# A change to a kernel

A Trainium2 kernel in Tile. Each change is traced through the code before it is run; then its result is given, and at the end why.

## The inputs

From the reference program:

~~~python
D_MODEL = 1024
BATCH = 1
SEQ = 1024
DEPTH = 2
NORM_EPS = 1e-6
N_MOD = 6
Q_BLOCK = 128
NEG_INF = -1e30
SSD_HEADS = 16
SSD_HEAD_DIM = 64
SSD_INNER = SSD_HEADS * SSD_HEAD_DIM
SSD_STATE = 128
SSD_GROUPS = 2
SSD_CONV = 4
SSD_CONV_CH = SSD_INNER + 2 * SSD_GROUPS * SSD_STATE
SSD_CHUNK = 128
MLA_HEADS = 8
MLA_Q_RANK = 384
MLA_KV_RANK = 256
MLA_NOPE = 64
MLA_ROPE = 32
MLA_V = 64
ROPE_THETA = 10000.0
GLA_HEADS = 4
GLA_DK = 128
GLA_DV = 256
GLA_GATE_RANK = 16
GLA_GATE_NORM = 16.0
GLA_CHUNK = 64
NSA_HEADS = 8
NSA_GROUPS = 2
NSA_HEAD_DIM = 64
NSA_CMP_BLOCK = 32
NSA_CMP_STRIDE = 16
NSA_CMP_HIDDEN = 256
NSA_SEL_BLOCK = 64
NSA_N_SEL = 16
NSA_WINDOW = 512
NSA_FORCE = 1e4
FFN_HIDDEN = -(-8 * D_MODEL // (3 * 256)) * 256
L0_SIZES = (SSD_INNER, SSD_CONV_CH, SSD_HEADS, MLA_Q_RANK, MLA_KV_RANK, MLA_ROPE)
L0_IN = sum(L0_SIZES)
L0_CAT = SSD_INNER + MLA_HEADS * MLA_V
L1_IN = sum(L1_SIZES)
L1_CAT = GLA_HEADS * GLA_DV + NSA_HEADS * NSA_HEAD_DIM
~~~

The reference program's inputs, by name, type and shape:

~~~text
x: float32 [1, 1024, 1024]
c: float32 [1, 1024]
positions: int32 [1, 1024]
l0_ada_w: float32 [1024, 6144]
l0_ada_b: float32 [6144]
l0_mix_pre_g: float32 [1024]
l0_mix_post_g: float32 [1024]
l0_w_in: float32 [1024, 3248]
l0_conv_w: float32 [4, 1536]
l0_conv_b: float32 [1536]
l0_dt_bias: float32 [16]
l0_a_log: float32 [16]
l0_d_skip: float32 [16]
l0_ssm_norm_g: float32 [1024]
l0_q_a_norm_g: float32 [384]
l0_w_q_b: float32 [384, 768]
l0_kv_a_norm_g: float32 [256]
l0_w_kv_b: float32 [256, 1024]
l0_w_out: float32 [1536, 1024]
l0_ffn_pre_g: float32 [1024]
l0_ffn_post_g: float32 [1024]
l0_w_gate: float32 [1024, 2816]
l0_w_up: float32 [1024, 2816]
l0_w_down: float32 [2816, 1024]
l1_ada_w: float32 [1024, 6144]
l1_ada_b: float32 [6144]
l1_mix_pre_g: float32 [1024]
l1_mix_post_g: float32 [1024]
l1_w_in: float32 [1024, 4392]
l1_w_gk2: float32 [16, 512]
l1_b_gk: float32 [512]
l1_gla_norm_g: float32 [256]
l1_cmp_pos: float32 [32, 64]
l1_cmp_k_w1: float32 [2048, 256]
l1_cmp_k_w2: float32 [256, 64]
l1_cmp_v_w1: float32 [2048, 256]
l1_cmp_v_w2: float32 [256, 64]
l1_w_out: float32 [1536, 1024]
l1_ffn_pre_g: float32 [1024]
l1_ffn_post_g: float32 [1024]
l1_w_gate: float32 [1024, 2816]
l1_w_up: float32 [1024, 2816]
l1_w_down: float32 [2816, 1024]
~~~

## The kernel

This version passes the check below. Parts that the changes do not touch are left out, as marked.

~~~python
import math
from contextlib import ExitStack
from itertools import islice
import numpy as np
import concourse.bass as bass
import concourse.tile as tile
from concourse import mybir
from concourse.masks import make_identity
F32 = mybir.dt.float32
F32R = mybir.dt.float32r
BF16 = mybir.dt.bfloat16
I32 = mybir.dt.int32
# ... lines 13 to 17 left out
P = 128
T = 1024
# ... lines 20 to 36 left out
class Trunk:
    def __init__(self, tc, I, O, dbg=None):
        self.tc, self.nc, self.I, self.O = tc, tc.nc, I, O
# ... lines 40 to 42 left out
        self.bg = []
        self.mod = {}
    def nm(self, s):
        self.n += 1
        return f"{s}_{self.n}"
    def pool(self, es, name, bufs=1, space=None, side=None):
        kw = {}
        if space is not None:
            kw["space"] = space
        if side is not None:
            kw["side"] = side
        if space is None or space is PSUM:
            kw["reuse_waits"] = "tile"
        return es.enter_context(self.tc.tile_pool(name=self.nm(name), bufs=bufs, **kw))
    def t(self, pool, shape, tag, dtype=F32, bufs=None):
        kw = {} if bufs is None else {"bufs": bufs}
        return pool.tile(list(shape), dtype, name=self.nm(tag), tag=tag, **kw)
# ... lines 60 to 73 left out
    def load_raw(self, src, width=1024):
        raw = self.t(self.rawp, [P, 1024], "raw", bufs=2)
        self.nc.sync.dma_start(raw[:, :width], src)
        return raw[:, :width]
    def split_w(self, pool, src, width=1024, tag="w", bufs=None, gains=None):
        nc = self.nc
        self.pump()
        raw = self.load_raw(src, width)
        hi = self.t(pool, [P, width], tag + "hi", F32R, bufs)
        lo = self.t(pool, [P, width], tag + "lo", F32R, bufs)
        if gains is None:
            nc.scalar.activation(hi, raw, AF.Copy)
            nc.vector.tensor_tensor(lo, raw, hi.bitcast(F32), op=ALU.subtract)
        else:
            w = width // len(gains)
            for i, g in enumerate(gains):
                c = slice(i * w, (i + 1) * w)
                nc.scalar.activation(hi[:, c], raw[:, c], AF.Copy, scale=g)
                nc.vector.scalar_tensor_tensor(lo[:, c], raw[:, c], g, hi[:, c].bitcast(F32), op0=ALU.mult,
                                               op1=ALU.subtract)
        return hi, lo
    def split(self, hi, lo, v, eng=None):
        self.nc.scalar.activation(hi, v, AF.Copy)
        (eng or self.nc.vector).tensor_tensor(lo, v, hi.bitcast(F32), op=ALU.subtract)
    def rstd(self, ss, n, inv_d, bufs=8):
# ... lines 99 to 103 left out
    def sumsq(self, x):
        ss = self.t(self.small, [P, 1], "ss", bufs=4)
        self.nc.scalar.activation(self.t(self.ring, [P, D], "junk", BF16, bufs=1), x, AF.Square, accum_out=ss)
# ... lines 107 to 115 left out
    def merge(*streams):
        live = [[0.0, total, gen] for total, gen in streams]
        while live:
            s = min(live, key=lambda v: v[0] / v[1])
            c = next(s[2], None)
# ... lines 121 to 128 left out
    def pump(self):
        while self.bg:
            if next(self.bg[0], self) is not self:
                return
            self.bg.pop(0)
    def drain(self):
        while self.bg:
# ... lines 136 to 140 left out
    def setup(self, es):
        nc, I = self.nc, self.I
        self.const = self.pool(es, "const")
        self.small = self.pool(es, "small")
        self.rawp = self.pool(es, "raw")
        self.dram = self.pool(es, "scratch", space=DRAM)
# ... lines 147 to 172 left out
    def setup_gains(self):
        nc, I, c = self.nc, self.I, self.const
        self.adab = []
        self.gains = {}
        for l in range(2):
            b = self.t(c, [P, 6 * KD], f"adab{l}")
            nc.sync.dma_start(b, I[f"l{l}_ada_bc"])
            self.adab.append(b)
            for s in ("mix", "ffn"):
                g = self.t(c, [P, KD], f"g{l}{s}")
                nc.sync.dma_start(g, I[f"l{l}_{s}_pre_g"])
                self.gains[l, s] = g
    def load_ada(self, src):
        raw = self.t(self.ring, [P, 1024], "ada", bufs=1)
        self.nc.sync.dma_start(raw, src)
        return raw
    def ada_acc(self, l, j, acc):
# ... lines 190 to 192 left out
        raw = load(0)
        for k in range(KD):
            yield 0.0
            if k == 0:
                nc.vector.tensor_scalar(acc, raw, self.cs[:, 0:1], None, op0=ALU.mult)
            else:
                nc.vector.scalar_tensor_tensor(acc, raw, self.cs[:, k:k + 1], acc, op0=ALU.mult, op1=ALU.add)
            if k + 1 < KD:
                raw = load(k + 1)
# ... lines 202 to 229 left out
    def ada_later(self, l, j, key):
        acc = self.t(self.ring, [P, 1024], "adaacc", bufs=1)
        yield from self.ada_acc(l, j, acc)
        sub = "mix" if j < 3 else "ffn"
        if j % 3 == 2:
            self.mod[key] = yield from self.ada_gate(l, j, acc, f"l{l}_{sub}_post_g")
# ... lines 236 to 240 left out
    def slab(self, n, dtype=F32R):
        return self.t(self.slabs, [P, 4, 512], f"slab{n % 8}", dtype)
    def hT_blocks(self, n):
        q = [(self.slab(n + 2 * k), self.slab(n + 2 * k + 1)) for k in range(2)]
# ... lines 245 to 248 left out
    def first_h(self, pool, hT):
        nc, I = self.nc, self.I
# ... lines 251 to 276 left out
        self.w0 = self.split_w(self.ring, I["l0_w_in"][0])
# ... lines 278 to 332 left out
    def store_x(self, xt, i, last=False):
        if last:
            self.nc.sync.dma_start(self.O["o"][i * P:(i + 1) * P, :], xt)
        else:
            d = self.t(self.dram, [P, D], f"x{i}", bufs=2)
            self.nc.sync.dma_start(d, xt)
            self.x[i] = d
    def dense_t(self, w, hT, half, ps, cols=slice(0, 512)):
        hi, lo = w
        for k in range(KD):
            self.mm3(ps, hi[:, k * P:(k + 1) * P], lo[:, k * P:(k + 1) * P],
# ... lines 344 to 346 left out
    def chunk(self, name, n, hT, each, after=None, bank=None, late=False, w=None, order=(0, 1)):
        if w is None:
            w = self.split_w(self.ring, self.I[name][n])
# ... lines 350 to 369 left out
    def side_by_side(self, *gens):
        live = list(gens)
        while live:
            live = [g for g in live if self.half(g)]
    def rope_tables(self, pool, tmp):
        nc, I = self.nc, self.I
# ... lines 376 to 386 left out
        nc.vector.tensor_scalar(k, k, magic, None, op0=ALU.subtract)
# ... lines 388 to 405 left out
    def softplus_parts(self, pool, x, shape, tag, bufs=2):
# ... lines 407 to 412 left out
        nc.vector.scalar_tensor_tensor(e, u, -1.0, e, op0=ALU.add, op1=ALU.subtract)
        nc.scalar.activation(u, u, AF.Ln)
        nc.vector.tensor_tensor(u, u, e, op=ALU.subtract)
# ... lines 416 to 421 left out
    def to_cat(self, dram, j, a):
        self.nc.sync.dma_start(dram[:, :, j, :].rearrange("t p c -> p t c"), a.rearrange("p (t c) -> p t c", c=P))
    def dt_chain(self, keep, tmp, dtT):
        nc, I, S = self.nc, self.I, self.S
# ... lines 426 to 449 left out
        S["csT"] = self.t(self.dram, [16, T], "csT")
        nc.sync.dma_start(S["csT"], csT)
    def mixer0_ssd(self, hT, keep):
        nc, I, S = self.nc, self.I, self.S
        S["xbc"] = self.t(self.dram, [NT, P, XBC_N, P], "xbc")
        S["z"] = self.t(self.dram, [NT, P, Z_N, P], "zs")
        S["y"] = self.t(self.dram, [NT, P, 8, P], "yraw")
        S["kpe"] = self.t(self.dram, [64, T], "kpe")
        kvh, kvl = S["kv"] = self.t(keep, [P, 2, T], "kvhi", F32R), self.t(keep, [P, 2, T], "kvlo", F32R)
        with ExitStack() as e:
# ... lines 460 to 498 left out
            def latent():
                sq = []
                for j in range(2):
                    sq.append(self.t(tmp, [P, T], "ca", bufs=3))
                    def each(h, hs, ps):
                        nc.scalar.activation(sq[j][:, hs], ps, AF.Square)
                        nc.scalar.activation(kvh[:, j, hs], ps, AF.Copy, scale=gkv[:, j:j + 1])
                        nc.vector.scalar_tensor_tensor(kvl[:, j, hs], ps, gkv[:, j:j + 1], kvh[:, j, hs].bitcast(F32),
                                                       op0=ALU.mult, op1=ALU.subtract)
# ... lines 508 to 514 left out
    def ssd_tile(self, pool, c):
# ... lines 516 to 539 left out
        for g in range(2):
            hs = slice(g * 8, g * 8 + 8)
            csb = self.t(pool, [P, 8, P], "csb", bufs=2)
            csbs.append(csb)
            nc.sync.dma_start(csb, S["csT"][g * 8:g * 8 + 8, c * P:(c + 1) * P].partition_broadcast(P))
            m = self.t(pool, [P, 8, P], "lm", bufs=2)
            ms.append(m)
            for h in range(8):
                nc.vector.tensor_scalar(m[:, h, :], csb[:, h, :], cs[:, g * 8 + h:g * 8 + h + 1], 0.0,
                                        op0=ALU.subtract, op1=ALU.min)
            nc.scalar.activation(m, m, AF.Exp)
            nc.vector.tensor_tensor(m, m, bcast(cbm[:, g, :], 1, 8), op=ALU.mult)
            nc.vector.tensor_tensor(dec[:, hs], csb[:, :, P - 1], cs[:, hs], op=ALU.subtract)
# ... lines 553 to 606 left out
    def mixer0_latent(self, hT, keep):
        nc, I, S = self.nc, self.I, self.S
# ... lines 609 to 611 left out
        with ExitStack() as e:
# ... lines 613 to 615 left out
            def dense():
                sq = []
                for j in range(3):
                    sq.append(self.t(tmp, [P, T], "sq", bufs=3))
                    def each(h, hs, ps):
                        nc.scalar.activation(sq[j][:, hs], ps, AF.Square)
                        nc.scalar.activation(qh[:, j, hs], ps, AF.Copy, scale=gq[:, j:j + 1])
                        nc.vector.scalar_tensor_tensor(ql[:, j, hs], ps, gq[:, j:j + 1], qh[:, j, hs].bitcast(F32),
                                                       op0=ALU.mult, op1=ALU.subtract)
# ... lines 625 to 639 left out
        nc, I, S = self.nc, self.I, self.S
# ... lines 641 to 666 left out
    def mla_pair(self, pool, p):
        nc, I, S = self.nc, self.I, self.S
# ... lines 669 to 681 left out
        for j in range(2):
# ... lines 683 to 694 left out
            qs.append((th, tl))
        o = self.t(pool, [P, T], "oT", bufs=1)
        for i in range(NT):
# ... lines 698 to 700 left out
            for j in range(2):
# ... lines 702 to 711 left out
                pts.append(self.p_transpose(pool, pm, i + 1))
# ... lines 713 to 749 left out
    def out_early(self, pool, wpool, l, gain, gated=False):
# ... lines 751 to 755 left out
        def pair(n, i, q):
            ct = self.t(pool, [P, 4, P], "cat", bufs=2)
            if gated and n == 0:
                z = self.t(pool, [P, 4, P], "catz", bufs=1)
                nc.sync.dma_start(ct, S["y"][i][:, 4 * q:4 * q + 4, :])
                nc.sync.dma_start(z, S["z"][i][:, 4 * q:4 * q + 4, :])
                nc.gpsimd.tensor_tensor(ct, ct, z, op=ALU.mult)
                nc.sync.dma_start(S["cat"][i][:, 4 * q:4 * q + 4, :], ct)
                nc.scalar.activation(z, ct, AF.Square)
                nc.gpsimd.tensor_tensor(z[:, 0:2, :], z[:, 0:2, :], z[:, 2:4, :], op=ALU.add)
                zs = self.t(pool, [P, P], "zsum", bufs=2)
                nc.gpsimd.tensor_tensor(zs, z[:, 0, :], z[:, 1, :], op=ALU.add)
            else:
                zs = None
                nc.sync.dma_start(ct, S["cat"][i][:, 4 * q:4 * q + 4, :])
            hi = self.t(pool, [P, 4, P], "cathi", F32R, bufs=2)
            lo = self.t(pool, [P, 4, P], "catlo", F32R, bufs=2)
            self.split(hi, lo, ct)
            return hi, lo, zs
        steps = [(n, i, q) for n in range(2) for i in range(NT) for q in range(2)]
        nxt = pair(*steps[0])
        for k, (n, i, q) in enumerate(steps):
            if i == q == 0:
                w = [self.split_w(wpool, self.I[f"l{l}_w_outA"][n, j], tag=f"wa{j}",
                                  gains=[g[:, 2 * j:2 * j + 1], g[:, 2 * j + 1:2 * j + 2]]) for j in range(4)]
            (hi, lo, zs), nxt = nxt, pair(*steps[k + 1]) if k + 1 < len(steps) else None
            if q == 0 or gated:
                ps = self.cx()
            for kk in range(4):
                wh, wl = w[2 * q + kk // 2]
                cs = HALVES[kk % 2]
                self.mm3(ps, hi[:, kk, :], lo[:, kk, :], wh[:, cs], wl[:, cs], kk == 0 and (q == 0 or gated),
                         kk == 3 and (q == 1 or gated))
                if kk == 1:
                    yield 1.3
            if zs is not None:
                pr = self.sm()
                nc.tensor.matmul(pr[:, 0:1], zs, self.ones[:, 0:1], start=True, stop=True)
                ss = self.t(self.small, [P, 1], "ss1", bufs=2)
                nc.vector.tensor_copy(ss, pr[:, 0:1])
                nc.gpsimd.tensor_copy(rs[:, i, q:q + 1], self.rstd(ss, 1, 1.0 / 512))
            if q == 0:
                y = self.t(pool, [P, 512], "yst", bufs=2)
                if gated:
                    nc.scalar.activation(y, ps, AF.Copy, scale=rs[:, i, 0:1])
            else:
                if gated:
                    nc.vector.scalar_tensor_tensor(y, ps, rs[:, i, 1:2], y, op0=ALU.mult, op1=ALU.add)
                else:
                    nc.scalar.copy(y, ps)
                nc.sync.dma_start(S["ypart"][i][:, HALVES[n]], y)
            yield 1.3
        self.wb = [self.split_w(wpool, self.I[f"l{l}_w_outB"][k], tag=f"wa{k}") for k in range(4)]
    def mix_cat(self, i):
        ct = self.t(self.mixp[0], [P, 4, P], "mcat", bufs=2)
        self.nc.sync.dma_start(ct, self.S["cat"][i][:, 8:12, :])
        return ct
    def mix_in(self, i):
        nc, S = self.nc, self.S
        near, far = self.mixp
        ct = self.mixc.pop(0)
        y = self.t(near, [P, D], "my0", bufs=1) if i % 3 == 0 else self.t(far, [P, D], "my1", bufs=2)
        nc.sync.dma_start(y, S["ypart"][i])
        pool = far if i % 2 else near
        hi = self.t(pool, [P, 4, P], "mhi", F32R, bufs=1)
        lo = self.t(pool, [P, 4, P], "mlo", F32R, bufs=1)
        self.split(hi, lo, ct, nc.gpsimd)
        return hi, lo, y
    def first_mix(self, pool):
        self.mixp = [pool, None]
        self.mixc = [self.mix_cat(0), self.mix_cat(1)]
        self.mix0 = self.mix_in(0)
    def mix_tiles(self, pool, gate, a, s, F, B):
        nc, S = self.nc, self.S
        xn = {}
        self.mixp[1] = pool
        for i in range(NT + 2):
            if i < NT:
                hi, lo, y = self.mix_in(i) if i else self.mix0
                if i + 2 < NT:
                    self.mixc.append(self.mix_cat(i + 2))
                xn[i] = y
                ps = self.big()
                self.natural(ps, [(hi[:, k, :], lo[:, k, :]) for k in range(4)], self.wb)
                nc.vector.tensor_tensor(y, y, ps, op=ALU.add)
                xt = self.postnorm(pool, y, i, gate)
                self.store_x(xt, i)
                self.normalise(xt, y)
            if i >= 2:
                self.to_blocks(xn.pop(i - 2), i - 2, a, s, F, B)
            yield
    def natural(self, ps, lhs, rhs):
        n = len(lhs)
        for k, ((hi, lo), (wh, wl)) in enumerate(zip(lhs, rhs)):
            for l, r in ((hi, wh), (hi, wl), (lo, wh)):
                for ms in HALVES:
# ... lines 852 to 886 stand in the diff
        blk = lambda: self.t(blkp, [P, 512], "blk", bufs=10)
        B = [(self.slab(2 * q), self.slab(2 * q + 1)) for q in range(2)]
        f12, f21, f11, f22 = (self.slab(k, F32) for k in range(4, 8))
        F = [[f11, f12], [f21, f22]]
        mixpool = self.pool(ew, "wout", side=far)
        mix = self.mix_tiles(mixpool, m[f"gate_m{l}"], m[f"af{l}"], m[f"sf{l}"], F, B)
        names = ("gate", "up")
        def product(ps, w, c, b, start):
            for k in range(4):
                cs = slice(c * 512 + k * P, c * 512 + (k + 1) * P)
                self.mm3(ps, w[0][:, cs], w[1][:, cs], b[0][:, k, :], b[1][:, k, :], start and k == 0, k == 3, True)
# ... lines 898 to 904 stand in the diff
            if place(n) < 3:
                return self.t(self.ring, [P, 1024], "whi", F32R), self.t(self.ring, [P, 1024], "wlo", F32R)
            s = self.slab(7).rearrange("p k c -> p (k c)")
            return s[:, :1024], s[:, 1024:]
        def wpair(w, cols, src, eng=None):
            hi, lo = w[0][:, cols], w[1][:, cols]
            nc.scalar.activation(hi, src, AF.Copy)
            (eng or nc.vector).tensor_tensor(lo, src, hi.bitcast(F32), op=ALU.subtract)
        FIRST, SECOND, BOTH = slice(0, 512), slice(512, 1024), slice(0, 1024)
# ... lines 914 to 920 stand in the diff
            nc.sync.dma_start(r, src)
            raws[mt, pm, which] = r
        def prep(mt, pm, j):
            w = wtile()
            a, b = raws.get((mt, pm, "a")), raws.get((mt, pm, "b"))
            if j == "h":
                wpair(w, BOTH, raws[mt, pm, "h"])
            elif j == 0:
                wpair(w, BOTH, a)
            elif j == 1:
                s = a[:, FIRST]
                tt(s, s, b[:, FIRST], op=ALU.subtract)
                wpair(w, SECOND, s)
                tt(s, b[:, SECOND], s, op=ALU.subtract)
                wpair(w, FIRST, s)
                tt(a[:, SECOND], a[:, SECOND], s, op=ALU.subtract)
                tt(b[:, FIRST], b[:, FIRST], b[:, SECOND], op=ALU.add)
            elif j == 2:
                wpair(w, BOTH, b)
            else:
                wpair(w, FIRST, a[:, SECOND])
            return w
        ublk, cblk = {}, {}
        def first(mt, pm, w):
            ps = self.cx()
            product(ps, w, 0, B[0], True)
            u = blk()
            nc.scalar.copy(u, ps)
            return ps, u
        def second(mt, pm, w, ps):
            product(ps, w, 1, B[1], False)
            if mt == 0:
                c = cblk[pm] = blk()
                nc.scalar.activation(c, ps, AF.Silu)
            else:
                tt(cblk[pm], cblk[pm], ps, op=ALU.mult)
                nc.sync.dma_start(hid[0, pm], cblk.pop(pm) if pm < self.HEADS else cblk[pm])
        for _ in range(6):
            next(mix)
        for pm in range(2):
            ws, ps = [], []
            for mt in range(2):
                w = self.t(self.ring, [P, 1024], "whi", F32R), self.t(self.ring, [P, 1024], "wlo", F32R)
                wpair(w, BOTH, self.load_raw(I[f"l{l}_w_{names[mt]}"][2 * pm]))
                ws.append(w)
            for mt in range(2):
                p, u = first(mt, pm, ws[mt])
                nc.sync.dma_start(uq[mt, pm], u)
                ps.append(p)
            next(mix)
            for mt in range(2):
                second(mt, pm, ws[mt], ps[mt])
# ... lines 973 to 978 stand in the diff
        T = {}
        gen = self.make_T((f11, f12, f21, f22), more, T)
        order = [(mt, p) for ps in (("1", "2"), ("6", "7"), ("4", "5"), ("3",)) for p in ps for mt in range(2)]
        WT = {"1": 0, "2": 0, "6": 1, "7": 1, "4": 2, "5": 2, "3": 3}
        seq = [(pm, mt, p) for pm in range(2, self.HEADS) for mt, p in order[:4]]
        seq += [(pm, mt, p) for pm in range(self.NM) for mt, p in order if pm >= self.HEADS or p not in "12"]
        def wkey(pm, mt, p):
            return pm, mt, "h" if pm < self.HEADS and p in "12" else WT[p]
        need, last = {}, {}
        for t, s in enumerate(seq):
            need.setdefault(wkey(*s), t)
            last[wkey(*s)] = t
        todo = sorted(need, key=lambda k: need[k])
        W = {}
# ... lines 993 to 1002 stand in the diff
                if place(n) in user and last[user[place(n)]] >= t:
                    break
                pm, mt, j = key = todo[0]
                if j == "h":
                    if (mt, pm, "h") not in raws:
                        break
                elif (mt, pm, "a") not in raws or (j and (mt, pm, "b") not in raws):
                    break
                todo.pop(0)
                user[place(n)] = key
# ... lines 1013 to 1023 stand in the diff
            ptt(s1, h12, h22, op=ALU.add)
            store(5, s1)
            ptt(s2, s1, h11, op=ALU.subtract)
            store(2, s2)
            ptt(s3, h11, h12, op=ALU.subtract)
            store(3, s3)
            ptt(h12, h21, s2, op=ALU.subtract)
            store(6, h12)
        def reload(pm):
            for mt in range(2):
                u = ublk[mt, pm] = blk()
                nc.sync.dma_start(u, uq[mt, pm])
# ... lines 1036 to 1049 stand in the diff
            if p == "1":
                st["x"], u = first(mt, pm, w)
                if pm < self.HEADS:
                    nc.sync.dma_start(uq[mt, pm], u)
                else:
                    ublk[mt, pm] = u
            elif p == "2":
                second(mt, pm, w, st["x"])
                if mt and pm == self.HEADS - 1:
                    reload(0)
            elif p == "6":
                ps = self.sm()
                product(ps, w, 0, T["2"], True)
                u = ublk[mt, pm]
                tt(u, u, ps, op=ALU.add)
            elif p == "7":
                if mt == 0:
                    big["z"] = self.big()
                ps = big["z"][:, HALVES[mt]]
                product(ps, w, 1, T["3"], True)
                st["u3"] = blk()
                tt(st["u3"], ublk[mt, pm], ps, op=ALU.add)
            elif p == "4":
                ps = big["z"][:, HALVES[mt]]
                product(ps, w, 1, T["4"], False)
                c = st["c21"] = blk()
                tt(c, ublk[mt, pm], ps, op=ALU.add)
                if mt == 0:
                    nc.scalar.activation(c, c, AF.Silu)
                else:
                    ptt(c, c, state[pm, 0]["c21"], op=ALU.mult)
                    nc.sync.dma_start(hid[1, pm], c)
            elif p == "5":
                if mt == 0 and pm < self.HEADS:
                    cblk[pm] = blk()
                    nc.sync.dma_start(cblk[pm], hid[0, pm])
                if mt and pm + 1 < self.HEADS:
                    reload(pm + 1)
                if mt == 0:
                    big["v"] = self.big()
                ps = big["v"][:, HALVES[mt]]
                product(ps, w, 0, T["1"], True)
                c = st["u3"]
                tt(c, c, ps, op=ALU.add)
                if mt == 0:
                    nc.scalar.activation(c, c, AF.Silu)
                else:
                    ptt(c, c, state[pm, 0]["u3"], op=ALU.mult)
                    nc.sync.dma_start(hid[4, pm], c)
            else:
                ps = big["v"][:, HALVES[mt]]
                product(ps, w, 0, T["b"], False)
                u = ublk[mt, pm]
                tt(u, u, ps, op=ALU.add)
                if mt == 0:
                    nc.scalar.activation(u, u, AF.Silu)
                    state[pm, 0]["u"] = u
                else:
                    g = state.pop((pm, 0))
                    finish(pm, g, u, st["u3"], st["c21"])
                    state.pop((pm, 1))
        self.drain()
        ef.close()
        en.close()
# ... lines 1114 to 1141 stand in the diff
        slots, used = {}, [0]
        def source(p, pm):
            if p in "123":
                k = p != "1"
                return I[f"l{l}_w_down"][(2 * pm + k) * P:(2 * pm + k + 1) * P, :][:, SECOND if p == "3" else FIRST]
# ... lines 1147 to 1153 stand in the diff
            return self.t(pools["near"], [P, 1024], "ab", bufs=4)
        def prep(n):
            p, pm = jobs[n]
            r = raw(n)
            nc.sync.dma_start(r[:, FIRST], hid[HID[p], pm])
            nc.sync.dma_start(r[:, SECOND], source(p, pm))
            k = n % NS
            if 6 <= k < 9:
                s = self.t(pools["far"], [P, 4, 512], f"x{k}", F32R)
            else:
                s = self.slab(k if k < 6 else k - 3)
            hi, lo = (s[:, k:k + 2, :].rearrange("p k c -> p (k c)") for k in (0, 2))
            nc.scalar.activation(hi, r, AF.Copy)
            tt(lo, r, hi.bitcast(F32), op=ALU.subtract)
            slots[n] = s
        def advance():
            while len(slots) < min(used[0] + NS, len(jobs)):
                prep(len(slots))
        for n in range(EARLY):
            prep(n)
            yield
        pool = pools["far"]
        y = self.t(pool, [P, NT, D], "y")
        acc = self.t(pool, [P, 4, 512], "uacc")
        def run(p, banks, start, then, after=None, each=None, whole=NM):
            n = ORDER.index(p) * NM
            def part(t, pm):
                s, ts = slots[n + pm], slice(t * P, (t + 1) * P)
                self.mm3(banks[t], s[:, 0, ts], s[:, 2, ts], s[:, 1, :], s[:, 3, :], start and pm == 0, pm == NM - 1,
                         True)
                if pm == NM - 1:
                    then(t, banks[t])
            for pm in range(whole):
                advance()
                for t in range(4):
                    part(t, pm)
                used[0] += 1
                if each:
                    each(pm)
            advance()
            for t in range(4):
                for pm in range(whole, NM):
                    part(t, pm)
                if after:
                    after(t)
            used[0] = n + NM
        def four():
            return [self.sm(), self.sm(), self.cx(), self.cx()]
        def pairs():
            b = [self.big() for _ in range(2)]
            return [b[k // 2][:, HALVES[k % 2]] for k in range(4)]
        def copy(dst):
            def then(t, ps):
                (nc.scalar.copy if t % 2 else nc.vector.tensor_copy)(dst(t), ps)
            return then
        def add(dst, src):
            def then(t, ps):
                tt(dst(t), src(t), ps, op=ALU.add)
            return then
        U = lambda t: acc[:, t, :]
        C11 = lambda t: y[:, t, FIRST]
        C12 = lambda t: y[:, t, SECOND]
        C21 = lambda t: y[:, t + 4, FIRST]
        C22 = lambda t: y[:, t + 4, SECOND]
        hT = {}
        def front(i):
            yi = y[:, i, :]
# ... lines 1221 to 1257 left out
    def spill(self, n, hT, dst, scale=1.0, silu=False, **kw):
        nc = self.nc
        u = []
        def each(h, hs, ps):
            if h == 0:
                u.append(self.t(self.ltmp, [P, T], "ca", bufs=3))
# ... lines 1264 to 1269 left out
    def mixer1_start(self, hT):
        nc, S = self.nc, self.S
        S["gq"] = self.t(self.dram, [4, P, T], "gq")
        S["gk"] = self.t(self.dram, [4, P, T], "gk")
        gt = []
        def misc(h, hs, ps):
            if h == 0:
                gt.append(self.t(self.ltmp, [P, T], "ca", bufs=3))
# ... lines 1278 to 1289 left out
    def mixer1_gla(self, hT, mid, side, starts):
        nc, I, S = self.nc, self.I, self.S
        S["gv"] = self.t(self.dram, [4, P, NT, 256], "gv")
        S["gg"] = self.t(self.dram, [4, P, 2, T], "gg")
        S["nq"] = self.t(self.dram, [4, P, T], "nq")
        S["glr"] = self.t(mid, [16, T], "glr")
        S["gate"] = self.t(mid, [P, NT, 24], "gate")
        with ExitStack() as e:
            tmp = self.ltmp = self.pool(e, "mix1", side=side)
            gp = self.pool(e, "gla", side=side)
# ... lines 1300 to 1313 left out
            for _ in gla_dense(0):
# ... lines 1315 to 1319 left out
    def dense_n(self, src, hT, out):
        w = [self.split_w(self.ring, s) for s in src]
# ... lines 1322 to 1336 left out
    def mixer1_nsa(self, hT, keep, side):
        nc, I, S = self.nc, self.I, self.S
# ... lines 1339 to 1344 left out
        with ExitStack() as e:
            tmp = self.pool(e, "nsakv", side=side)
            cp = self.t(tmp, [P, 2, 16], "cmppos")
            nc.sync.dma_start(cp, I["cmp_pos"])
            def to_compress(b):
                z = self.t(tmp, [P, T + 16], "zc", bufs=2)
                nc.gpsimd.memset(z[:, T:], 0.0)
                for _ in self.chunk("l1_w_in", 21 + b, hT, lambda h, hs, ps: nc.scalar.copy(z[:, hs], ps)):
                    pass
                return z
            def keys(b):
                def each(h, hs, ps):
                    for g in range(2):
                        src = slice(g * 64, g * 64 + 64)
                        oth = slice(64 - g * 64, P - g * 64)
                        hi, lo = S["khi"][b][g], S["klo"][b][g]
                        for dst in (src, oth):
                            nc.scalar.activation(hi[dst, hs], ps[src, :], AF.Copy)
                        for dst in (src, oth):
                            nc.vector.tensor_tensor(lo[dst, hs], ps[src, :], hi[src, hs].bitcast(F32), op=ALU.subtract)
# ... lines 1365 to 1369 left out
    def compress(self, tmp, z, cp, b):
        nc, I, S = self.nc, self.I, self.S
        kv = "kv"[b]
        hh = self.cx()
        for r in range(2):
            zb = self.t(tmp, [P, 8, 2, 64], "zb")
            src = z[:, r * 16:r * 16 + T].rearrange("p (n k e) -> p e k n", k=8, e=2)
            for g in range(2):
                gs = slice(g * 64, g * 64 + 64)
                for q in range(2):
                    nc.vector.tensor_tensor(zb[q * 64:q * 64 + 64, :, g, :], src[gs, q],
# ... lines 1381 to 1420 left out
        nc, I, S = self.nc, self.I, self.S
# ... lines 1422 to 1429 left out
    def gla_head(self, pool, h):
        nc, I, S = self.nc, self.I, self.S
# ... lines 1432 to 1444 left out
        nc.vector.scalar_tensor_tensor(x, x, 0.0, l, op0=ALU.min, op1=ALU.subtract)
# ... lines 1446 to 1452 left out
        def decayed(lev):
# ... lines 1454 to 1458 left out
            if w > 1:
                nc.gpsimd.tensor_tensor(yv[:, :, 0, :], ref, bv[:, :, 0, :], op=ALU.subtract)
                nc.gpsimd.tensor_tensor(yv[:, :, 1, :], bv[:, :, 1, :], ref, op=ALU.subtract)
                nc.scalar.activation(y, y, AF.Exp, scale=SC)
                nc.vector.tensor_tensor(yv[:, :, 0, :], yv[:, :, 0, :], vw(k)[:, :, 0, :], op=ALU.mult)
            else:
                nc.gpsimd.tensor_copy(yv[:, :, 0, :], vw(q)[:, :, 0, :])
                nc.gpsimd.tensor_tensor(yv[:, :, 1, :], bv[:, :, 1, :], ref, op=ALU.subtract)
# ... lines 1467 to 1482 left out
        for lev in range(7):
# ... lines 1484 to 1504 left out
            if lev == 6:
                nc.gpsimd.tensor_tensor(kd.rearrange("p (c l) -> p c l", l=P), bcast(bch[:, :, P - 1], 2, P), bch, op=ALU.subtract)
# ... lines 1507 to 1538 left out
        for m in range(2):
            sq.append(self.t(pool, [P, T], "gy", bufs=3))
# ... lines 1541 to 1555 left out
    def nsa_heads(self, pool):
        cur = {}
        yield from self.nsa_prep(pool, 0, cur)
        for hg in range(4):
# ... lines 1560 to 1562 left out
            for c in self.nsa_tiles(pool, hg, cur):
                yield c
                n += 1
                if n % 4 == 0:
                    yield next(prep, 0.0)
            yield from prep
            cur = nxt
    def nsa_prep(self, pool, hg, out):
        nc, I, S = self.nc, self.I, self.S
# ... lines 1572 to 1578 left out
        for g in range(2):
            src = slice(g * 64, g * 64 + 64)
            oth = slice(64 - g * 64, P - g * 64)
            q = self.t(pool, [P, T], f"nq{g}", F32R, bufs=2)
            nc.scalar.activation(q[src, :], qf[src, :], AF.Copy)
            nc.vector.tensor_tensor(q[oth, :], qf[src, :], q[src, :].bitcast(F32), op=ALU.subtract)
            qs.append(q)
# ... lines 1586 to 1588 left out
        for h in range(2):
# ... lines 1590 to 1602 left out
            nc.vector.tensor_tensor(e, e, bcast(mx, 3, 64), op=ALU.subtract)
# ... lines 1604 to 1620 left out
    def nsa_tiles(self, pool, hg, ops):
# ... lines 1622 to 1624 left out
        for i in range(NT):
            tk = slice(i * P, (i + 1) * P)
            po = self.sm()
            for b in range(2):
                pts = []
                k0 = 0 if b == 0 else max(0, i - 4)
                nb = i + 1 - k0
                n = nb * P
                for g in range(2):
                    ps = self.big()
                    kh, kl = S["khi"][b][g], S["klo"][b][g]
                    for c in range(0, n, 512):
                        w = min(512, n - c)
                        w2 = max(w, 256)
                        if k0 * P + c + w2 > T:
                            w2 = w
                        kc = slice(k0 * P + c, k0 * P + c + w2)
                        oc = slice(c, c + w2)
                        nc.tensor.matmul(ps[:, oc], qs[g][:, tk], kh[:, kc], start=True, stop=False)
                        nc.tensor.matmul(ps[:, oc], qs[g][:, tk], kl[:, kc], start=False, stop=True)
                    end = 1024 if b == 0 else 1664
                    e = self.softmax_bias(pool, ps[:, :n], bias[:, end - n:end], 16.0 ** -g,
                                          gate[:, i, g * 4 + hg, 1 + b:2 + b])
                    pts.append(self.p_transpose(pool, e, nb))
                    yield 0.35 * nb
                for kb in range(nb):
                    for g in range(2):
                        gs = slice(g * 64, g * 64 + 64)
                        nc.tensor.matmul(po[gs, :P], S["V"][:, k0 + kb, b * P + g * 64:b * P + g * 64 + 64],
                                         pts[g][:, kb, :], start=(b == 0 and kb == 0), stop=False)
            nc.tensor.matmul(po[:, :P], S["vcbd"], pcT[:, tk], start=False, stop=True)
            nc.vector.tensor_copy(o[:, tk], po[:, :P])
            if hg == 3:
                nc.sync.dma_start(S["cat"][i][:, 8 + hg, :], o[:, tk])
        if hg < 3:
            self.to_cat(S["cat"], 8 + hg, o)
    def softmax_bias(self, pool, ps, bias, scale, gate):
        nc = self.nc
        n = ps.shape[-1]
        nm = self.t(self.small, [P, 1], "nm", bufs=4)
        e = self.t(pool, [P, 1024], "pexp", bufs=self.np)[:, :n]
        nc.vector.tensor_tensor_reduce(e, ps, bias, -scale, 3e38, op0=ALU.add, op1=ALU.min, accum_out=nm)
        rs = self.t(self.small, [P, 1], "rs", bufs=4)
        nc.scalar.activation(e, e, AF.Exp, bias=nm, scale=-1.0, accum_out=rs)
        nc.vector.tensor_scalar(rs, rs, 1e-30, None, op0=ALU.max)
        nc.vector.reciprocal(rs, rs)
        nc.vector.tensor_scalar(rs, rs, gate, None, op0=ALU.mult)
        nc.gpsimd.tensor_scalar(e, e, rs, 0.0, op0=ALU.mult, op1=ALU.add)
        return e
    def scratch(self):
        self.S = {"cat": self.t(self.dram, [NT, P, CAT_N, P], "cat"), "ypart": self.t(self.dram, [NT, P, D], "ypart")}
    def h_pools(self, es, side):
        self.ring = self.pool(es, "ring", bufs=3, side=side)
        self.slabs = self.pool(es, "slabs", side=side)
    def layer0(self, ew):
        self.scratch()
        with ExitStack() as e0:
            self.h_pools(e0, "right")
            hT = [self.hT_blocks(4 * h) for h in range(2)]
            with ExitStack() as e:
                self.first_h(self.pool(e, "pre"), hT)
            self.bg = [self.ada_later(0, 2, "gate_m0"), self.ada_later(0, 3, "sf0"), self.ada_later(0, 4, "af0")]
            ek = ExitStack()
            self.mixer0_ssd(hT, self.pool(ek, "keep0"))
            self.mixer0_latent(hT, self.pool(ek, "keepq"))
            self.drain()
        wpool = self.pool(ew, "outW", side="right")
        with ek:
# ... lines 1693 to 1699 stand in the diff
        self.bg = [self.ada_later(1, 2, "gate_m1"), self.ada_later(1, 3, "sf1"), self.ada_later(1, 4, "af1")]
        with ExitStack() as em:
            mid = self.pool(em, "mid1", side="right")
            self.mixer1_gla(hT, mid, "right", starts)
            keep = self.pool(em, "keep1", side="right")
            self.mixer1_nsa(hT, keep, "right")
            self.drain()
            close_hT()
            wpool = self.pool(ew, "outW", side="left")
# ... lines 1709 to 1715 stand in the diff
        with ExitStack() as es:
            self.setup(es)
            m = self.mod
            near, far = "left", "right"
            for l in range(2):
                ew = ExitStack()
                if l == 0:
                    self.layer0(ew)
                else:
                    self.layer1(ew, hT, e0.close, self.starts)
                e0 = ExitStack()
                self.h_pools(e0, near)
                self.bg = [self.ada_later(l, 5, f"gf{l}")]
                if l == 0:
                    self.bg += [self.ada_later(1, 0, "s1"), self.ada_later(1, 1, "a1")]
                hT = self.ffn(l, near, far, ew)
                near, far = far, near
            e0.close()
    def next_starts(self, hT):
        self.scratch()
        self.starts = self.mixer1_start(hT)
        return self.starts
def _colform(v):
    v = np.asarray(v)
    return v.reshape(-1, P).T
def _chunks(w):
    K, N = w.shape
    return w.reshape(K // P, P, N // P, P).transpose(2, 1, 0, 3).reshape(N // P, P, K)
def lay_out(inp):
    a = {k: np.asarray(v) for k, v in inp.items()}
    L = {}
    L["x"] = a["x"].reshape(T, D)
    L["c"] = _colform(a["c"].reshape(D))
    L["positions"] = a["positions"].reshape(T)
    inv = (10000.0 ** (-np.arange(0, 32, 2) / 32)).astype(np.float32)
    r = np.arange(P)
    L["rope_inv"] = np.stack([inv[r % 16], np.where(r % 32 < 16, -1.0, 1.0)], 1).astype(np.float32)
    L["rep32"] = (np.arange(64)[:, None] % 32 == r[None, :] % 32).astype(np.float32)
    for l in range(2):
        L[f"l{l}_ada_w"] = a[f"l{l}_ada_w"]
        L[f"l{l}_ada_b"] = a[f"l{l}_ada_b"].reshape(1, 6 * D)
        L[f"l{l}_ada_bc"] = _colform(a[f"l{l}_ada_b"])
        for s in ("mix", "ffn"):
            L[f"l{l}_{s}_pre_g"] = _colform(a[f"l{l}_{s}_pre_g"])
            L[f"l{l}_{s}_post_g"] = a[f"l{l}_{s}_post_g"].reshape(1, D)
        L[f"l{l}_w_gate"] = _chunks(a[f"l{l}_w_gate"])
        L[f"l{l}_w_up"] = _chunks(a[f"l{l}_w_up"])
        L[f"l{l}_w_down"] = a[f"l{l}_w_down"]
    w = a["l0_w_in"]
    z, xbc, dt, qa, kva, kpe = np.split(w, np.cumsum([1024, 1536, 16, 384, 256]), axis=1)
    sw = np.concatenate([kpe[:, 16:], kpe[:, :16]], 1)
    misc = np.concatenate([kpe, sw, dt, dt, dt, dt], 1)
    L["l0_w_in"] = _chunks(np.concatenate([misc, qa, kva, xbc, z], 1))
    L["l0_conv_w"] = a["l0_conv_w"].reshape(4, XBC_N, P).transpose(2, 1, 0)
    L["l0_conv_b"] = _colform(a["l0_conv_b"])
    L["dt_par"] = np.stack([a["l0_dt_bias"], a["l0_a_log"]])
    L["l0_d_skip"] = _colform(np.repeat(a["l0_d_skip"], 64))
    L["l0_ssm_norm_g"] = _colform(a["l0_ssm_norm_g"])
    L["l0_q_a_norm_g"] = _colform(a["l0_q_a_norm_g"])
    L["l0_kv_a_norm_g"] = _colform(a["l0_kv_a_norm_g"])
    wq = a["l0_w_q_b"].reshape(384, MLA_H, 96)
    nope, pe = wq[:, :, :64], wq[:, :, 64:]
    sw = np.concatenate([pe[:, :, 16:], pe[:, :, :16]], 2)
    ev = np.concatenate([nope, pe, sw], 2)
    od = np.concatenate([pe, sw, nope], 2)
    wq = np.where((np.arange(MLA_H) % 2 == 0)[None, :, None], ev, od).reshape(384, MLA_H * P)
# ... lines 1782 to 1797 left out
    L["l1_gla_g"] = _colform(np.tile(a["l1_gla_norm_g"], 4))
# ... lines 1799 to 1819 left out
    arrays, I = {}, {}
# ... lines 1821 to 1823 left out
        I[name] = nc.dram_tensor(key, a.shape, mybir.dt.from_np(a.dtype), kind="ExternalInput").ap()
# ... lines 1825 to 1829 left out
~~~

## The check

Each version is built for the chip and then run in the instruction-level simulator with its race detector on. The run must end, and the outputs must be finite and agree with the reference within bounds. A version can fail by a data race, a semaphore race, a deadlock, NaN or inf, wrong values, a read of memory that it has not written, or a refusal by the build. The simulator fills memory that was never written with NaN and refuses most reads of bytes that still belong to an earlier tile. Tile gives a tile its slot at its first write; tiles of one tag take their slots in the order in which the code first writes them, while other ready work may be reordered; a deadlock over slots is found when the kernel is built.

## Change 1, to the kernel above

~~~diff
--- before.py
+++ after.py
@@ -852,35 +852,37 @@
                     self.nc.tensor.matmul(ps[:, ms], l, r[:, ms], start=(k == 0 and l is hi and r is wh),
                                           stop=(k == n - 1 and l is lo))
     NM = NHC // 2
-    HEADS = 4
+    HEADS = 5
     def make_T(self, F, pool, T):
         nc = self.nc
         tt = nc.vector.tensor_tensor
         f11, f12, f21, f22 = F
         room = lambda k, dtype=F32R: self.t(pool, [P, 4, 512], f"T{k}", dtype)
-        def pair(src, hi, lo, eng):
+        def pair(src, hi, lo):
             nc.scalar.activation(hi, src, AF.Copy)
-            eng.tensor_tensor(lo, src, hi.bitcast(F32), op=ALU.subtract)
+            tt(lo, src, hi.bitcast(F32), op=ALU.subtract)
             return hi, lo
         tt(f11, f12, f11, op=ALU.subtract)
         t2 = room(6, F32)
         tt(t2, f22, f11, op=ALU.subtract)
-        tt(f21, f21, t2, op=ALU.subtract)
-        T["2"] = pair(t2, room(0), room(1), nc.vector)
+        T["2"] = pair(t2, room(0), room(1))
         yield
         tt(f12, f22, f12, op=ALU.subtract)
-        T["3"] = pair(f12, room(2), room(6), nc.vector)
-        T["4"] = pair(f21, room(3), self.slab(4), nc.gpsimd)
+        tt(f21, f21, t2, op=ALU.subtract)
+        T["3"] = pair(f12, room(2), room(6))
         yield
-        T["1"] = pair(f11, room(4), self.slab(5), nc.vector)
-        T["b"] = pair(f22, room(5), self.slab(6), nc.gpsimd)
+        T["4"] = pair(f21, room(3), self.slab(4))
+        yield
+        T["1"] = pair(f11, room(4), self.slab(5))
+        yield
+        T["b"] = pair(f22, room(5), self.slab(6))
         yield
     def ffn(self, l, near, far, ew):
         nc, I, m = self.nc, self.I, self.mod
         S = self.S
         tt, ptt = nc.vector.tensor_tensor, nc.gpsimd.tensor_tensor
         hid = self.t(self.dram, [7, self.NM, P, 512], "hid")
-        wt = self.t(self.dram, [2, self.NM, P, 1024], "wt")
+        wt = self.wt
         uq = self.t(self.dram, [2, self.HEADS, P, 512], "uq")
         en = ExitStack()
         blkp = self.pool(en, "blk", side=near)
@@ -898,7 +900,7 @@
         turns, user = [0], {}
         extra = {}
         def place(n):
-            return n % 3 if n < 6 else (n - 6) % 4
+            return n % 3 if n < 9 else (n - 9) % 4
         def wtile():
             n = turns[0]
             turns[0] += 1
@@ -914,7 +916,7 @@
         raws = {}
         def load(mt, pm, which):
             src = I[f"l{l}_w_{names[mt]}"][2 * pm + (which == "b")]
-            if which == "b":
+            if which == "b" or pm == 2 and which == "h":
                 r = self.t(self.rawp, [P, 1024], "raw", bufs=2)
             else:
                 r = self.t(extra["pool"], [P, 1024], "rawa", bufs=4)
@@ -973,6 +975,8 @@
             next(mix)
         next(mix, None)
         ew.close()
+        em = ExitStack()
+        em.enter_context(self.tc.manual_schedule())
         ef = ExitStack()
         more = self.pool(ef, "more", side=far)
         extra["pool"] = self.pool(ef, "fw", side=far)
@@ -993,10 +997,12 @@
         loads = [(mt, pm, "h") for pm in range(2, self.HEADS) for mt in range(2)]
         loads += [(mt, pm, which) for pm in range(self.NM) for which in "ab" for mt in range(2)]
         free = {"a": 4, "b": 2}
+        def home(mt, pm, which):
+            return "b" if which == "b" or pm == 2 and which == "h" else "a"
         state = {}
         def advance(t):
-            while loads and free[loads[0][2].replace("h", "a")]:
-                free[loads[0][2].replace("h", "a")] -= 1
+            while loads and free[home(*loads[0])]:
+                free[home(*loads[0])] -= 1
                 load(*loads.pop(0))
             while todo and need[todo[0]] - t <= 6:
                 n = turns[0]
@@ -1013,11 +1019,14 @@
                 W[key] = prep(mt, pm, j)
                 if j == 2:
                     free["b"] += 1
-                if j in (3, "h"):
+                if j == 3:
                     free["a"] += 1
+                if j == "h":
+                    free[home(mt, pm, j)] += 1
         def finish(pm, g, u, u3, c21):
             def store(n, v):
                 nc.sync.dma_start(hid[n, pm], v)
+            ptt = tt if pm == self.NM - 1 else nc.gpsimd.tensor_tensor
             h11, h21, h22, h12 = cblk.pop(pm), c21, u3, u
             ptt(h12, h12, g["u"], op=ALU.mult)
             s1, s2, s3 = g["u"], g["c21"], g["u3"]
@@ -1036,14 +1045,13 @@
         big = {}
         pools = {}
         out = self.ffn_out(l, hid, wt, extra["pool"], pools)
-        self.bg.append(self.down_sums(l, wt))
         for t, (pm, mt, p) in enumerate(seq):
             advance(t)
-            if pm >= 1 and t > 20 and t % 2 == 0:
+            if t > 24 and t % 3 == 0:
                 self.pump()
-            if len(seq) - 7 <= t < len(seq) - 3:
+            if len(seq) - t in (7, 6, 5, 4, 2, 1):
                 next(out)
-            if t in (0, 2, 4):
+            if t in (0, 6, 8, 10, 12):
                 next(gen)
             st = state.setdefault((pm, mt), {})
             w = W.get(wkey(pm, mt, p))
@@ -1114,28 +1122,32 @@
         with ExitStack() as eo:
             pools["near"] = self.pool(eo, "ab", side=near)
             pools["far"] = self.pool(eo, "fout", side=far)
-            return next(out)
-    def down_sums(self, l, wt):
+            hT = next(out)
+        em.close()
+        return hT
+    def down_sums(self, l):
         nc = self.nc
         tt = nc.gpsimd.tensor_tensor
         FIRST, SECOND = HALVES
+        self.wt = self.t(self.dram, [2, self.NM, P, 1024], f"wt{l}")
         for pm in range(self.NM):
-            c, d = (self.t(self.ring, [P, 1024], tag, bufs=1) for tag in ("ada", "adaacc"))
+            c, d = (self.t(self.rawp, [P, 1024], "raw", bufs=2) for _ in range(2))
             for k, r in enumerate((c, d)):
                 nc.sync.dma_start(r, self.I[f"l{l}_w_down"][(2 * pm + k) * P:(2 * pm + k + 1) * P, :])
-            yield 0.0
+            yield 1.0
             tt(c[:, FIRST], c[:, SECOND], c[:, FIRST], op=ALU.subtract)
             tt(c[:, SECOND], d[:, SECOND], c[:, SECOND], op=ALU.subtract)
+            yield 1.0
             tt(d[:, SECOND], d[:, SECOND], c[:, FIRST], op=ALU.subtract)
             tt(d[:, FIRST], d[:, FIRST], d[:, SECOND], op=ALU.subtract)
             for k, r in enumerate((c, d)):
-                nc.sync.dma_start(wt[k, pm], r)
-            yield 0.0
+                nc.sync.dma_start(self.wt[k, pm], r)
+            yield 1.0
     def ffn_out(self, l, hid, wt, fw, pools):
         nc, I, m = self.nc, self.I, self.mod
         tt = nc.vector.tensor_tensor
         FIRST, SECOND = HALVES
-        NM, EARLY, NS = self.NM, 4, 11
+        NM, EARLY, NS = self.NM, 6, 11
         ORDER = "1267453"
         HID = {"1": 0, "2": 1, "6": 2, "7": 3, "4": 4, "5": 5, "3": 6}
         jobs = [(p, pm) for p in ORDER for pm in range(NM)]
@@ -1147,7 +1159,7 @@
             k, c = {"5": (0, FIRST), "7": (0, SECOND), "4": (1, FIRST), "6": (1, SECOND)}[p]
             return wt[k, pm][:, c]
         def raw(n):
-            if n < 2:
+            if n < 2 or n in (4, 5):
                 return self.t(fw, [P, 1024], "rawa", bufs=4)
             if n < 4 or n % 3 == 0:
                 return self.t(self.rawp, [P, 1024], "raw", bufs=2)
@@ -1693,7 +1705,8 @@
             with ExitStack() as e:
                 self.np, self.nt = 2, 2
                 self.merge((175.0, self.mla(self.pool(e, "mla"))),
-                           (80.0, self.out_early(self.pool(e, "outA"), wpool, 0, "l0_ssm_norm_g", True)))
+                           (80.0, self.out_early(self.pool(e, "outA"), wpool, 0, "l0_ssm_norm_g", True)),
+                           (33.0, self.down_sums(0)))
                 self.first_mix(wpool)
         self.dump("cat", self.S["cat"])
     def layer1(self, ew, hT, close_hT, starts):
@@ -1709,7 +1722,8 @@
             with ExitStack() as e:
                 self.np, self.nt = 4, 4
                 self.merge((200.0, self.nsa_heads(self.pool(e, "nsa", side="right"))),
-                           (80.0, self.out_early(self.pool(e, "outA", side="right"), wpool, 1, "l1_gla_g")))
+                           (80.0, self.out_early(self.pool(e, "outA", side="right"), wpool, 1, "l1_gla_g")),
+                           (33.0, self.down_sums(1)))
                 self.first_mix(wpool)
         self.dump("cat1", self.S["cat"])
     def run(self):
~~~

### Trace

1. Hunks, in order.
- `HEADS` goes 4 to 5. `make_T` puts every subtraction on the vector engine, moves `tt(f21, f21, t2)` and yields five times; tags T0 to T6, slab4 to slab6.
- `wt` becomes `self.wt`. `place` starts its four-way rotation at n=9; tags whi, wlo, slab7.
- `load` sends the pm=2 "h" tiles to tag raw (2 slots), and `home` counts them as "b".
- `manual_schedule` is entered after `ew.close()` and closed at the end of `ffn`.
- `finish` uses the vector engine for pm=10. Pumps, `next(out)` and `next(gen)` fire at new t.
- `down_sums` holds two raw tiles, writes DRAM tag `wt{l}`, and joins both `merge` calls. `EARLY` goes 4 to 6; raw(4) and raw(5) use rawa.

2. Sizes. FFN_HIDDEN is 2816, so NHC is 22 and `NM` is 11. `seq` has 3·4 + 5·10 + 6·14 = 146 entries: t 0–11 are heads of pm 2–4, t 12–61 are pm 0–4, and t 62–145 are pm 5–10.

3. `make_T`. Does the moved subtraction change a value? f21 uses t2, and f12 is changed separately; t2 was built from f22 and the new f11, as before. `room(6)` is taken again for T["3"] after `tt(f21, f21, t2)` and after T["2"], so t2 has no later reader. slab(4), the old f12, is rewritten at t=8 after T["3"] read it at t=6. slab(5) (f21) is rewritten at t=10 after T["4"], and slab(6) (f11) at t=12 after T["1"]. First uses are T["2"] at 12, T["3"] at 14, T["4"] at 16, T["1"] at 18 and T["b"] at 20. All are produced first; five calls meet five yields.

4. Can slab(7) be claimed while f22 is still needed? In program order that would block for ever. Keys run n=0–5 for the h tiles, 6 and 7 for (0,mt,1), 8 and 9 for (0,mt,2), 10 and 11 for (0,mt,3), and 12 for (1,0,1). `place(12)` is 3, and its need is 22, so `need - t <= 6` holds it to t≥16. f22 is last read by T["b"] at t=12. The order is right.

5. Are weights ready in time? By `last[...] >= t`: n3 is prepared at t=3 (need 5), n4 at 4 (need 8), n5 at 7 (need 9), n6 at 8 (need 12), n7 at 11 (need 13), n8 at 12 (need 16), n9 at 15 (need 17), n10 at 16 (need 20), n11 and n12 at 19 (needs 21, 22), n13 at 20 (need 23). Later, n18 waits for n14's last use at 28, so it comes at 29 with need 32. In pm≥5 each place is reused four keys later, for example next-pm j0 at 14 after j2's last use at 10. No `W.get` yields None here. The ring tags whi and wlo rotate over three slots in the same order.

6. Raw counts. At t=0 the two pm=2 tiles take both raw slots and pm 3 and 4 take four rawa. Preparing n0 and n1 returns b=2 through `free[home(mt, pm, j)] += 1`; n2 returns an a. (0,0,a) loads at t=1, (0,1,a) and both b tiles of pm 0 at t=4. n6 at t=8 finds (0,0,a) and (0,0,b). n8 frees a b at t=12, and (1,0,b) loads at 13. Each load follows in code the last read of the tile it replaces.

7. Does a fixed order overfill `blk` (10 slots)? The peak in a head pm is 2 ublk, 2 u3, 2 c21, 1 cblk and 2 from `reload(pm + 1)`, which is 9. For pm≥5 it is 7. `uq` grows with `HEADS`, and all indices stay below 5; `reload(0)` at pm=4 reads rows stored before the loop.

8. Early down jobs. For pm=10, offsets 0–3 use B, 8–9 use T["4"], 10–11 T["1"], 12–13 T["b"]. `len(seq) - t` of 7, 6, 5, 4, 2, 1 is offset 7, 8, 9, 10, 12, 13. Jobs 0–3 overwrite slabs 0–3 after B's last read at offset 3. Job 4 overwrites slab 4 at 12, after offset 9; job 5 overwrites slab 5 at 13, after offset 11. The rawa sequence ends (10,0,a), (10,1,a), n0, n1, n4, n5; the two a tiles are finished by their j=3 prep around offsets 7 and 8. Jobs 2 and 3 take raw after the j=2 preps. Jobs 4 and 5 do not touch `pools["near"]`, which does not yet exist. Six yields meet six calls, so the seventh `next(out)` returns hT. Jobs 0–5 read `hid[0, 0..5]`, stored long before.

9. `down_sums` in `merge`: c and d hold both raw slots across yields while `split_w` asks for a third. Is that a deadlock? This stretch lies outside `manual_schedule`. c's remaining work is two subtractions and a store, none of which reads the waiting tile, and ready work may go ahead of it. First-write order stays c, d, third, so c is released and the third follows. The 33 yields of 1.0 match the total 33.0. `self.wt` is set at the first step, before `ffn` reads it, and each layer has its own tag. The arithmetic is unchanged in content and runs on GpSimd in SBUF, which it may access.

10. `finish`: `ptt` becomes local and is assigned before any use; its operands are SBUF blocks, legal on the vector engine.

11. PSUM under the fixed order: `z` lives from "7" to "4" and `v` from "5" to "3", so the loop never holds both at once. `cx` holds two between "1" and "2". What `ada_gate` allocates when pumped is left out, as are the pool sizes and much of `front`; no fault is inferred from them. The pump's visible part loads "ada" again only after its last read.

12. Weighing: the riskiest access is a slot claimed under the fixed order ahead of its previous owner's last read, slab(7) above all; `need[todo[0]] - t <= 6` holds it until after T["b"]. The third raw request in `merge` closes by reordering. No printed line shows a fault. What remains is the unprinted front code and PSUM use under `manual_schedule`, where a deadlock would be the likely form. The forecast is a pass.

Verdict before the run: it passes the check (chance of passing: 75 in 100).

### Result

The version passed the check.

## Why change 1 passed

A near version deadlocked:

~~~text
DeadlockException: Deadlock detected!
Tile slab7_1567_7822 (needed by I-7823, InstActivation from kernel.py::913) is waiting for a slot of tag 'slab7' of pool 'slabs_1359' (bufs=1); all of that tag's slots are held by slab7_1370_6813.
Tile raw_1572_7845 (needed by I-7846, InstDMACopy from kernel.py::923) is waiting for a slot of tag 'raw' of pool 'raw_3' (bufs=2); all of that tag's slots are held by raw_1536_7646, raw_1571_7843.
If the tiles on a line above must be live at the same time, raise bufs= for their tag or give some of them another tag.
  line 1840, in kernel: with tile.TileContext(nc) as tc:
~~~

From that version to this one:

~~~diff
--- before.py
+++ after.py
@@ -901,5 +901,5 @@
         extra = {}
         def place(n):
-            return n % 3 if n < 6 else (n - 6) % 4
+            return n % 3 if n < 9 else (n - 9) % 4
         def wtile():
             n = turns[0]
~~~

The easiest break was the first claim of slab7 as a weight slot. f22 sits in `self.slab(7)`, and its last reader is the fifth step of `make_T`, `T["b"] = pair(f22, ...)`, issued by `next(gen)` at t=12. In that iteration `advance(t)` comes first, and the code order is fixed by `self.tc.manual_schedule()`.

With `HEADS = 5` the six "h" keys take n=0 to 5. The near version's `(n - 6) % 4` gives place 3 to n=9, key (0,1,2), needed at 17. n=8 is prepared at t=12, once n=5's last use (11) has passed; n=9 then follows at once, as place 3 has no user and its raws are loaded. So `wpair` asks for slab7 before f22's last reader is issued.

The message shows this: an InstActivation at `nc.scalar.activation(hi, src, AF.Copy)` waits for slab7, held by slab7_1370, likely f22. The raw line is likely a consequence: the blocked `wpair` still has to read a raw tile.

In this version `n % 3 if n < 9 else (n - 9) % 4` first gives place 3 to n=12, needed at 22. `need[todo[0]] - t <= 6` keeps it to t≥16, and n=11's wait for n=8's last use (18) makes it 19. The rule, a slot cannot pass on before its holder's last read, comes from code and message.

The trace in hindsight. The forecast was right. Step 4 decided it: f22's last reader is issued at t=12 and place 3 is first claimed by n=12, which recounts to t=19, as step 5 has it. The near version's deadlock is the block that step 4 asked about: place 3 is claimed there by n=9 at t=12, three preparations and seven trips earlier than n=12 at t=19. Step 9 has one miscount: at the first yield three subtractions, not two, still touch c, since `tt(d[:, SECOND], d[:, SECOND], c[:, FIRST], op=ALU.subtract)` reads it; that read does not wait for the third raw tile either, so the argument stands. The counts of 146 entries, 33 yields, 9 blocks and six early jobs all recount.

Step 11 rested on left-out lines for the PSUM pools and for what `ada_gate` allocates. Step 9 rested on ready work passing the third raw request. The result settles both doubts for the build and the simulator, though not for a chip.

To carry over. When a slot rotation starts to reuse a tile's tag under a fixed schedule, find the first index that claims the tag and the trip at which it is prepared, and compare that with the trip that issues the old tile's last read, counting which call comes first inside the trip. Repeat this when a count such as `HEADS` shifts the indices.
